# A change to a kernel

A Trainium2 kernel in raw Bass. Each change is traced through the code before it is run; then its result is given, and at the end why.

## The inputs

From the reference program:

~~~python
D_MODEL = 1024
BATCH = 1
SEQ = 512
DEPTH = 2
DEC_BATCH = 8
DEC_SEQ = 1
PAST_LEN = 1024
PAGE_SIZE = 128
SB_HEADS = 8
SB_HEAD_DIM = 64
D_SB = SB_HEADS * SB_HEAD_DIM
Q_BLOCK = 128
SB_BIAS_INIT = -7.0
POOL_WINDOWS = (2, 4, 8, 16)
N_POOL_GROUPS = len(POOL_WINDOWS)
D_POOL = D_MODEL // 2
POOL_GD = D_POOL // N_POOL_GROUPS
POOL_HIST = max(POOL_WINDOWS) - 1
D_CONV = D_MODEL
CONV_WIDTH = 31
CONV_HIST = CONV_WIDTH - 1
N_EXPERT_GROUPS = 4
EXPERTS_PER_GROUP = 4
N_EXPERTS = N_EXPERT_GROUPS * EXPERTS_PER_GROUP
TOP_K_IN_GROUP = 2
D_EXPERT = D_MODEL // 2
D_PLE = 256
N_AB_LAYERS = (DEPTH + 1) // 2
N_C_LAYERS = DEPTH // 2
EPS = 1e-6
kernel_name = 'stickbreak_pool_conformer_hmoe_decoder_step'
~~~

The reference program's inputs, by name, type and shape:

~~~text
x_prompt: float32 [1, 512, 1024]
x_sample: float32 [8, 1, 1024]
p_prompt: float32 [2, 1, 512, 256]
p_sample: float32 [2, 8, 1, 256]
cache_k: float32 [1, 80, 128, 8, 64]
cache_v: float32 [1, 80, 128, 8, 64]
state_pool: float32 [1, 8, 15, 512]
state_conv: float32 [1, 8, 30, 1024]
page_table: int32 [8, 8]
norm_mix: float32 [2, 1024]
norm_ffn: float32 [2, 1024]
norm_final: float32 [1024]
w_in_ab: float32 [1, 1024, 2048]
sb_bias: float32 [1, 8]
w_pool: float32 [1, 4, 128, 128]
pool_scale: float32 [1, 512]
w_out_ab: float32 [1, 1024, 1024]
w_in_c: float32 [1, 1024, 2048]
w_dw: float32 [1, 31, 1024]
b_dw: float32 [1, 1024]
ln_g_c: float32 [1, 1024]
ln_b_c: float32 [1, 1024]
w_out_c: float32 [1, 1024, 1024]
w_rg: float32 [2, 1024, 4]
b_rg: float32 [2, 4]
w_re: float32 [2, 1024, 16]
b_re: float32 [2, 16]
w_gate_e: float32 [2, 16, 1024, 512]
w_up_e: float32 [2, 16, 1024, 512]
w_down_e: float32 [2, 16, 512, 1024]
w_ple: float32 [2, 256, 1024]
w_ple_gate: float32 [2, 1024, 1024]
b_ple_gate: float32 [2, 1024]
g_ple_gate: float32 [2, 1024]
~~~

## The kernel

This version passes the check below. Parts that the changes do not touch are left out, as marked.

~~~python
from contextlib import ExitStack
import concourse.bass as bass
from concourse import mybir
ALU = mybir.AluOpType
ACT = mybir.ActivationFunctionType
F32 = mybir.dt.float32
R32 = mybir.dt.float32r
I32 = mybir.dt.int32
AX = mybir.AxisListType.X
P = 128
D = 1024
KT = D // P
TP, TS = 512, 8
T = TP + TS
HALF = T // 2
RT, NRT = 104, 5
SBH, DH = 8, 64
PAGES, PAGE = 8, 128
KEYS = 8
PIECES = 4
SUB = PAGE // KEYS
N_PHYS = 80
DPOOL, PW = 512, (2, 4, 8, 16)
# ... lines 24 to 38 left out
PAD = 16
# ... lines 40 to 43 left out
MULT = 1.0 / D
G_MIX, G_FFN, G_FIN, B_DW, LN_G, LN_B, B_PG, G_PG, P_SC = 0, 16, 32, 40, 48, 56, 64, 80, 96
# ... lines 46 to 61 left out
UNITS, FIRST_EXPERT = unit_plan()
UNIT = {u: n for n, u in enumerate(UNITS)}
# ... lines 64 to 72 left out
def dense_plan():
    order = [("x", i, "dve") for i in range(5)] + [("params", 0, "dve")]
    def norm(i):
        order.append(("norm", i, "act"))
    def moe(layer):
        order.append(("logits", layer, "dve"))
        order.extend(("rows", (layer, i), "act") for i in range(NRT))
        order.append(("rank", layer, "dve"))
        order.append(("table", layer, "dve"))
        order.extend(("combine", (layer, d), "dve") for d in range(KT))
    def ple(layer):
        order.extend(("pT", (layer, i), "act") for i in range(2))
        for m in range(KT):
            order.append(("pgate", (layer, m), "act"))
# ... lines 87 to 94 stand in the diff
    moe(0)
    norm(2)
    ple(0)
    norm(3)
    order += [("chist", i, "dve") for i in range(2)]
    for m in range(KT):
        order += [("cg", m, "act"), ("ca", m, "dve")]
    order += [("crow", 0, "act"), ("csrow", 0, "act")]
    order += [("conv", m, "act") for m in range(CONV_DVE, KT)]
    order += [("mean", 0, "act"), ("var", 0, "act")]
    order += [("woutc", m, "dve") for m in range(KT)]
# ... lines 106 to 112 left out
    for n, (name, i, engine) in enumerate(order):
# ... lines 114 to 116 left out
JOBS = dense_plan()
BY_NUMBER = sorted(JOBS.values())
def decoder_step(nc, a, out):
    with ExitStack() as ctx:
        def sb(name, shape, dt=F32):
            return ctx.enter_context(nc.sbuf_tensor(name, shape, dt))
# ... lines 123 to 127 left out
        def sem(name):
            return ctx.enter_context(nc.semaphore(name))
# ... lines 130 to 132 left out
        ps = ctx.enter_context(nc.psum_tensor("ps", [P, 8, 512], F32))
        ps_flat = ps[:].rearrange("p a b -> p (a b)")
# ... lines 135 to 144 left out
        before = sb("before", [P, P])
# ... lines 146 to 150 left out
        one = sb("one", [P, 1])
        sbb = sb("sbb", [P, SBH])
# ... lines 153 to 161 left out
        after = sb("after", [P, P])
# ... lines 163 to 187 left out
        kT = ar(4, T)
        v_tok = ar(NRT, 512)
        up = ar(4, PAD + T)
# ... lines 191 to 194 left out
        k_tok = ar(NRT, 512)
# ... lines 196 to 199 left out
        qbc = ar(2, 512)
        zz = ar(TS, KEYS, SBH)
        zl = ar(TS, KEYS, SBH)
        zr = qbc.rearrange("p a (b f h) -> p (a b) f h", b=TS, f=KEYS)[:, 0:TS]
# ... lines 204 to 264 left out
        s_kused = sem("s_kused")
        s_filled = sem("s_filled")
        s_drained = {"act": sem("s_drained_act"), "dve": sem("s_drained_dve")}
# ... lines 268 to 278 left out
        s_qbc = [sem(f"s_qbc{i}") for i in range(2)]
        s_kq = sem("s_kq")
        s_hist, s_upz, s_cuz = sem("s_hist"), sem("s_upz"), sem("s_cuz")
        s_kout, s_vout = sem("s_kout"), sem("s_vout")
        s_cs, s_turned, s_own = sem("s_cs"), sem("s_turned"), sem("s_own")
        s_zf, s_zs, s_ab, s_ln = sem("s_zf"), sem("s_zs"), sem("s_ab"), sem("s_ln")
        s_sp, s_spm, s_cf, s_dd = sem("s_sp"), sem("s_spm"), sem("s_cf"), sem("s_dd")
        s_we, s_wm, s_pv, s_ot = sem("s_we"), sem("s_wm"), sem("s_pv"), sem("s_ot")
        s_zv, s_za, s_zw, s_vo = sem("s_zv"), sem("s_za"), sem("s_zw"), sem("s_vo")
# ... lines 288 to 314 left out
        def unit(n):
            return slots[SLOT[n]][0][:]
# ... lines 317 to 324 left out
        def drain_wait(eng, name, i):
            n = JOBS[(name, i)][0]
            eng.wait_ge(s_filled, n + 1)
            return slot(n)
# ... lines 329 to 333 left out
        def unit_wait(eng, n):
            if is_cache(UNITS[n]):
                eng.wait_ge(s_cland[SLOT[n]], 16 * landed_count(n))
            else:
                eng.wait_ge(s_wland[SLOT[n]], 16 * landed_count(n))
        def h_wait(eng, upd, k):
            if upd == "x":
                eng.wait_ge(s_drained["dve"], JOBS[("x", 4)][2])
            elif upd[:3] == "ple":
                eng.wait_ge(s_h, 8 * int(upd[3]) + k + 1)
            else:
                job = ("combine", (int(upd[3]), k)) if upd[:3] == "moe" else (upd, k)
                eng.wait_ge(s_drained["dve"], JOBS[job][2])
# ... lines 347 to 352 left out
        def used_wait(eng, n):
            u = UNITS[n]
            if u[0] == "k":
                eng.wait_ge(s_kused, u[1] + 1)
# ... lines 357 to 360 left out
            else:
# ... lines 362 to 365 left out
                eng.wait_ge(s_filled, JOBS[last][0] + 1)
# ... lines 367 to 379 left out
        def _(sp):
            def free_wait(n):
                if unit_before(n) is not None:
                    used_wait(sp, unit_before(n))
            def load(n):
# ... lines 385 to 387 left out
                sp.dma_start(dst, src).then_inc(s_wland[SLOT[n]], 16)
            x_src = a["x_prompt"][0].rearrange("(i p) d -> p i d", p=P)
            sp.dma_start(x_tok[:, :, 0:D // 2], x_src[:, :, 0:D // 2]).then_inc(s_in, 16)
            sp.dma_start(x_tok[:, :, D // 2:D], x_src[:, :, D // 2:D]).then_inc(s_rest, 16)
            sp.dma_start(x_smp, a["x_sample"][:, 0, :]).then_inc(s_rest, 16)
            for g in range(PAGES):
                sp.dma_start(page_of[SUB * g:SUB * g + SUB, :], a["page_table"][:, g].partition_broadcast(SUB),
                             allow_slow_non_contiguous=True).then_inc(s_pt, 16)
            load(0)
# ... lines 397 to 403 stand in the diff
            sp.dma_start(out["pool_sample"][0, :, HIST - 1, :], q_row[:, 1, :]).then_inc(s_kout, 16)
            sp.wait_ge(s_drained["dve"], JOBS[("urow", 0)][2])
            sp.dma_start(out["pool_prompt"][0, 0], u_row).then_inc(s_kout, 16)
            sp.wait_ge(s_drained["act"], JOBS[("v", 2)][2])
            sp.dma_start(out["v_prompt"][0, 0].rearrange("(i p) h d -> p i (h d)", p=P), v_tok[:, 0:4, :]).then_inc(s_vout, 16)
            sp.dma_start(out["v_sample"][0, :, 0].rearrange("b h d -> b (h d)"), v_tok[0:TS, 4, :]).then_inc(s_vout, 16)
            load(UNIT[("w_out_ab", 0)])
            load(UNIT[("w_out_ab", 1)])
            for layer in range(2):
# ... lines 413 to 422 left out
                def expert_load(n, w, e):
                    sp.dma_start(*expert_part(w, e, n % RING)).then_inc(s_wland[SLOT[n]], 16)
# ... lines 425 to 429 left out
                def load_step_in_loop(e0, e):
                    n = u0 + 3 * e0 - 1
                    for i, (w, x, kind) in enumerate(((gate, e, "gate"), (upw, e, "up"), (down, e - 1, "down"))):
                        sp.wait_ge(s_hused, half_units(kind, layer, x - 2))
# ... lines 434 to 445 left out
                sp.wait_ge(s_tab, 2 * layer + 2)
                more = sp.value_load(flag[0:1, 0:1], min_val=0, max_val=1)
                with sp.If(more > 0):
                    with sp.Fori(0, EXTRA) as n:
                        column = sp.value_load(extra[0:1, 0, bass.ds(n, 1)], min_val=0, max_val=NE * BLK - 1)
                        with sp.If(column > 0):
                            e = sp.value_load(extra[0:1, 1, bass.ds(n, 1)], min_val=0, max_val=NE - 1)
                            sp.wait_ge(ov[layer]["eused"], n + 1)
                            for s, w in enumerate((gate, upw, down)):
                                sp.dma_start(*expert_part(w, e, s)).then_inc(ov[layer]["land"], 16)
                            sp.wait_ge(ov[layer]["eused"], n + 2)
                            sp.sem_inc(ov[layer]["spdone"], 1)
# ... lines 458 to 460 left out
        def _(pool):
# ... lines 462 to 469 left out
            def link(ins):
                steps[0] += 1
                ins.then_inc(s_pool, 1)
                pool.wait_ge(s_pool, steps[0])
# ... lines 474 to 490 left out
            def load_cache(kind, b):
                n = UNIT[(kind, b)]
                if unit_before(n) is not None:
                    used_wait(pool, unit_before(n))
                pool.indirect_dma_start(unit(n), None, cache[kind],
                                        bass.IndirectOffsetOnAxis(ap=cache_row[:, b:b + 1], axis=0),
                                        bounds_check=last_cache_row, oob_is_err=False).then_inc(s_cland[SLOT[n]], 16)
            pool.wait_ge(s_rows, 1)
            load_cache("k", 0)
            load_cache("k", 1)
            stored(pool.dma_start(out["pool_sample"][0, :, 0:HIST - 1, :], a["state_pool"][0, :, 1:HIST, :]))
            stored(pool.dma_start(out["conv_sample"][0, :, 0:CHIST - 1, :], a["state_conv"][0, :, 1:CHIST, :]))
            pool.wait_ge(s_filled, JOBS[("params", 0)][0] + 1)
            pool.memset(up[:, :, 0:PAD], 0.0).then_inc(s_upz, 1)
            pool.dma_start(hist_rows, a["state_pool"][0].rearrange("b r c -> (b r) c")).then_inc(s_hist, 16)
# ... lines 506 to 538 stand in the diff
                    ins = pool.affine_select(out=buf[:, at:at + P], in_=buf[:, at:at + P], compare_op=ALU.is_gt,
                                             fill=0.0, base=0, pattern=[[1, P]], channel_multiplier=-1)
                return ins
            def mask_weights(h):
                pool.wait_ge(s_we, h + 1)
                mask(zs[:, h % 2, :]).then_inc(s_wm, 1)
            for h in range(SBH):
                if h:
# ... lines 547 to 554 stand in the diff
            for layer in range(2):
                routed = 2 * layer
                h_wait(pool, "wout" if layer == 0 else "woutc", KT - 1)
                pool.dma_start(wr[:, :, 0:NG], a["w_rg"][layer].rearrange("(k p) c -> p k c", p=P)).then_inc(s_rin, 16)
                pool.dma_start(wr[:, :, NG:20], a["w_re"][layer].rearrange("(k p) c -> p k c", p=P)).then_inc(s_rin, 16)
# ... lines 560 to 565 left out
                link(pool.iota(vals, [[T, 2], [RT, NRT]], base=1, channel_multiplier=1,
# ... lines 567 to 617 left out
                pool.wait_ge(s_filled, JOBS[("combine", (layer, KT - 1))][0] + 1)
                pool.dma_start(p_tok, a["p_prompt"][layer, 0].rearrange("(i p) c -> p i c", p=P)).then_inc(s_pin[0], 16)
                pool.dma_start(p_smp, a["p_sample"][layer, :, 0, :]).then_inc(s_pin[1], 16)
                if layer == 0:
# ... lines 622 to 626 left out
                    pool.wait_ge(s_drained["act"], JOBS[("csrow", 0)][2])
# ... lines 628 to 630 left out
            for i in range(5):
                pool.wait_ge(s_drained["act"], JOBS[("y", i)][2])
# ... lines 633 to 639 left out
        def _(act):
            steps = [0]
            def link(ins):
                steps[0] += 1
                ins.then_inc(s_act, 1)
                act.wait_ge(s_act, steps[0])
# ... lines 646 to 651 left out
            act.dma_start(sbb[:], a["sb_bias"][0].partition_broadcast(P)).then_inc(s_in2, 16)
            act.dma_start(wpool[:], a["w_pool"][0].rearrange("g c d -> c g d")).then_inc(s_in2, 16)
            def copy_out(name, i, dst, src_of):
                s = drain_wait(act, name, i)
                nc.scalar.activation(dst, src_of(s), ACT.Copy).then_inc(s_drained["act"], 1)
            def halves(s):
                return s[:, :, 0:HALF]
            def square(q, k, src):
                if k >= 2:
                    act.wait_ge(s_sqadd, 8 * q + k - 1)
                nc.scalar.activation(sq[:, k % 2, 0:T], src[:, k, :], ACT.Square).then_inc(s_sq, 1)
            def norm(i, upd, squared=0):
# ... lines 664 to 666 left out
                s = drain_wait(act, "norm", i)
                nc.scalar.activation(rms[:].rearrange("p (a b) -> p a b", a=2), halves(s), ACT.Sqrt,
                                     bias=eps[:], scale=MULT).then_inc(s_drained["act"], 1)
            act.wait_ge(s_const, 1)
            norm(0, "x")
            two = lambda t: t.rearrange("p (a b) -> p a b", a=2)
# ... lines 673 to 687 stand in the diff
            def weights(h):
                act.wait_ge(s_dd, h + 1)
                nc.scalar.activation(zs[:, h % 2, :], zs[:, h % 2, :], ACT.Exp).then_inc(s_we, 1)
            for h in range(SBH):
                zb, eb = zs[:, h % 2, :], ex[:, h % 2, :]
                act.wait_ge(s_zf, h + 1)
# ... lines 694 to 707 stand in the diff
            for layer in range(2):
                if layer:
                    norm(4, "woutc")
                for i in range(NRT):
                    s = drain_wait(act, "rows", (layer, i))
# ... lines 713 to 718 left out
                    act.wait_ge(s_drained["act"], JOBS[("rows", (layer, i))][2])
                    act.dma_start(x_rows[layer][i * RT:(i + 1) * RT, :], xr[:, par, :]).then_inc(s_xr[par], 16)
                for n in range(2):
                    act.wait_ge(s_ri, 2 * layer + n + 1)
                    v = rs[:, 0, :] if n == 0 else rs[:, 1, 0:NRT]
                    nc.scalar.activation(v, v, ACT.Exp).then_inc(s_ro, 1)
                u0 = FIRST_EXPERT[layer]
                def high_part(hu0, j, free=True):
# ... lines 727 to 732 left out
                    nc.scalar.activation(high[hu0 % 4], unit(n)[:, at:at + HU], ACT.Copy).then_inc(s_hi, 1)
# ... lines 734 to 743 left out
                def expert_step(e0, j, last=False, base=NE * layer):
# ... lines 745 to 750 left out
                    nc.scalar.activation(sil, ps[:, 0, :], ACT.Silu).then_inc(s_sil, 1)
# ... lines 752 to 763 left out
                act.wait_ge(s_filled, JOBS[("rows", (layer, NRT - 1))][0] + 1)
                high_part(0, 0, free=False)
                high_part(1, 0, free=False)
                act.wait_ge(s_filled, JOBS[("table", layer)][0] + 1)
# ... lines 768 to 783 left out
                with act.If(more > 0):
                    with act.Fori(0, EXTRA) as n:
                        column = act.value_load(extra[0:1, 0, bass.ds(n, 1)], min_val=0, max_val=NE * BLK - 1)
                        with act.If(column > 0):
# ... lines 788 to 791 left out
                            nc.scalar.activation(sil, ps[:, 0, :], ACT.Silu).then_inc(o["sil"], 1)
# ... lines 793 to 796 left out
                s = drain_wait(act, "pT", (layer, 0))
                nc.scalar.activation(pT[:, :, 0:TP], s, ACT.Copy).then_inc(s_drained["act"], 1)
                s = drain_wait(act, "pT", (layer, 1))
                nc.scalar.activation(pT[:, :, TP:T], s[:, 0, 0:16].rearrange("p (k c) -> p k c", k=2),
                                     ACT.Copy).then_inc(s_drained["act"], 1)
                for m in range(KT):
                    s = drain_wait(act, "pgate", (layer, m))
                    if 8 * layer + m >= 2:
                        act.wait_ge(s_sig, 8 * layer + m - 1)
                    nc.scalar.activation(two(sig[:, m % 2, :]), halves(s), ACT.Sigmoid,
                                         bias=prm[:, B_PG + 8 * layer + m:B_PG + 8 * layer + m + 1]
# ... lines 808 to 814 left out
                for m in range(KT):
                    s = drain_wait(act, "cg", m)
                    if m >= 2:
                        act.wait_ge(s_cu, m - 1)
                    nc.scalar.activation(two(csig[:, m % 2, :]), halves(s), ACT.Sigmoid).then_inc(s_drained["act"], 1)
# ... lines 820 to 822 left out
                for m in range(CONV_DVE, KT):
                    for c in range(CW):
                        if n >= 4:
                            act.wait_ge(s_dused, n - 3)
                        nc.scalar.activation(diag[:, n % 4, :], ident[:], ACT.Copy,
                                             scale=wdw[:, m, c:c + 1]).then_inc(s_diag, 1)
                        n += 1
                    s = drain_wait(act, "conv", m)
                    nc.scalar.activation(acc[:, m, 0:TP], s[:, 0, :], ACT.Identity,
                                         bias=prm[:, B_DW + m:B_DW + m + 1], scale=1.0).then_inc(s_drained["act"], 1)
                s = drain_wait(act, "mean", 0)
                nc.scalar.activation(two(rms[:]), halves(s), ACT.Copy, scale=MULT).then_inc(s_drained["act"], 1)
# ... lines 835 to 837 left out
                s = drain_wait(act, "var", 0)
                nc.scalar.activation(two(rms[:]), halves(s), ACT.Sqrt, bias=eps[:], scale=MULT).then_inc(s_drained["act"], 1)
                for k in range(KT):
                    act.wait_ge(s_lnx, k + 1)
                    nc.scalar.activation(xnT[:, k, :], acc[:, k, :], ACT.Silu, bias=prm[:, LN_B + k:LN_B + k + 1],
                                         scale=prm[:, LN_G + k:LN_G + k + 1]).then_inc(s_silu, 1)
# ... lines 844 to 850 left out
        def _(dve):
            steps = [0]
            v = nc.vector
            def link(ins):
                steps[0] += 1
                ins.then_inc(s_dve, 1)
                dve.wait_ge(s_dve, steps[0])
            def halves(s):
                return s[:, :, 0:HALF]
            def two(t):
                return t.rearrange("p (a b) -> p a b", a=2)
# ... lines 862 to 868 left out
            def norm(i, upd, gain, added=0):
                for k in range(added, KT):
                    add_square(i + (i > 3), k)
                dve.wait_ge(s_drained["act"], JOBS[("norm", i)][2])
                link(v.reciprocal(rstd[:], rms[:]))
                for k in range(KT):
                    h_wait(dve, upd, k)
                    v.scalar_tensor_tensor(xnT[:, k, :], hT[:, k, :], prm[:, gain + k:gain + k + 1], rstd[:],
                                           ALU.mult, ALU.mult).then_inc(s_xn, 1)
# ... lines 878 to 881 left out
            v.tensor_tensor(cache_row[:], cache_row[:], part_of[:].broadcast_to([P, TS]), ALU.add).then_inc(s_rows, 1)
            for i in range(4):
                s = drain_wait(dve, "x", i)
                v.tensor_copy(hT[:, 2 * i:2 * i + 2, 0:TP], s).then_inc(s_drained["dve"], 1)
            s = drain_wait(dve, "x", 4)
            v.tensor_copy(hT[:, :, TP:T], s[:, 0, 0:KT * TS].rearrange("p (k c) -> p k c", k=KT)
                          ).then_inc(s_drained["dve"], 1)
            s = drain_wait(dve, "params", 0)
# ... lines 890 to 893 left out
            for g, w in enumerate(PW):
                link(v.tensor_scalar(cfix[:, g, :], cfix[:, g, :], float(w), None, ALU.min))
            link(v.reciprocal(cfix[:], cfix[:]))
            for g, w in enumerate(PW):
                link(v.tensor_scalar(cfix[:, g, :], cfix[:, g, :], float(w), None, ALU.mult))
# ... lines 899 to 913 stand in the diff
                    dst = sq[:, level % 2, :]
                    at = 2 * width - 1
                    link(v.tensor_tensor(dst[:, at:528], src[:, at:528], src[:, at - width:528 - width], ALU.add))
                    src, width = dst, 2 * width
                link(v.tensor_tensor(src[:, PAD:PAD + 16], src[:, PAD:PAD + 16], cfix[:, g, :], ALU.mult))
                link(v.tensor_copy(hist[:, g, :, HIST], up[:, g, PAD + TP:PAD + T]))
                link(v.scalar_tensor_tensor(up[:, g, PAD:PAD + TP], src[:, PAD:PAD + TP], 1.0 / w,
                                            up[:, g, PAD:PAD + TP], ALU.mult, ALU.subtract))
# ... lines 922 to 975 stand in the diff
                zb, eb = zs[:, h % 2, :], ex[:, h % 2, :]
                dve.wait_ge(s_zs, h + 1)
                if h >= 2:
                    dve.wait_ge(s_cf, h - 1)
# ... lines 980 to 985 stand in the diff
                zb = zs[:, h % 2, :]
                dve.wait_ge(s_cf, h + 1)
                v.tensor_tensor(zb, zb, cstick, ALU.subtract).then_inc(s_dd, 1)
            def attend_out(p):
                dve.wait_ge(s_pv, 2 * p + 2)
                v.tensor_copy(xnT[:, p, 0:TP], ps[:, 6, :]).then_inc(s_ot, 1)
            def sample_out(b):
                dve.wait_ge(s_vused, b + 1)
                if b >= 2:
                    dve.wait_ge(s_turned, b - 1)
# ... lines 996 to 1006 stand in the diff
            own = ps_flat[:, 1280:1280 + 4 * TS * SBH].rearrange("p (j b h) -> p j b h", j=4, b=TS)
            for j in range(4):
                v.tensor_copy(xnT[0:64, j, TP:T], own[0:64, j, :, 2 * j])
                ins = v.tensor_copy(xnT[64:P, j, TP:T], own[64:P, j, :, 2 * j + 1])
            ins.then_inc(s_own, 1)
            for m in range(4):
                s = drain_wait(dve, "poolproj", m)
                v.tensor_scalar(two(xnT[:, 4 + m, :]), halves(s), prm[:, P_SC + m:P_SC + m + 1], None, ALU.mult
                                ).then_inc(s_drained["dve"], 1)
            def add_to_h(name, i, m):
                s = drain_wait(dve, name, i)
                v.tensor_tensor(two(hT[:, m, :]), two(hT[:, m, :]), halves(s), ALU.add).then_inc(s_drained["dve"], 1)
# ... lines 1019 to 1023 left out
            for layer in range(2):
# ... lines 1025 to 1029 left out
                s = drain_wait(dve, "logits", layer)
                v.tensor_tensor(lg, s[0:RT, 0, 0:100].rearrange("p (i c) -> p i c", c=20),
                                br.unsqueeze(1).broadcast_to([RT, NRT, 20]), ALU.add).then_inc(s_drained["dve"], 1)
                dve.wait_ge(s_drained["dve"], JOBS[("logits", layer)][2])
# ... lines 1034 to 1044 left out
                v.tensor_tensor(r20(0), gl, b4(r5(2)), ALU.subtract).then_inc(s_ri, 1)
# ... lines 1046 to 1053 left out
                v.tensor_tensor(rs[:, 1, 0:NRT], r5(10), r5(6), ALU.subtract).then_inc(s_ri, 1)
# ... lines 1055 to 1058 left out
                v.tensor_tensor(cnt, f16(m1), f16(m2), ALU.add).then_inc(s_cnt, 1)
                s = drain_wait(dve, "rank", layer)
# ... lines 1061 to 1068 left out
                dve.sem_inc(s_drained["dve"], 1)
# ... lines 1070 to 1088 left out
                s = drain_wait(dve, "table", layer)
# ... lines 1090 to 1097 left out
                dve.sem_inc(s_drained["dve"], 1)
                dve.sem_inc(s_tab, 1)
                u0 = FIRST_EXPERT[layer]
                def low_part(hu0, j):
# ... lines 1102 to 1105 left out
                    v.tensor_tensor(w_lo, w, high[hu0 % 4].bitcast(F32), ALU.subtract).then_inc(s_lo, 1)
                def turn_tokens(e, base=NE * layer):
                    dve.wait_ge(s_xt, base + e + 1)
                    v.tensor_tensor(xgT_lo, ps[:, 6:8, :].rearrange("p a (k c) -> p (a k) c", c=CAP),
                                    xgT_r.bitcast(F32), ALU.subtract).then_inc(s_xtl, 1)
                def hidden(e, base=NE * layer):
                    dve.wait_ge(s_hused, half_units("up", layer, e))
                    dve.wait_ge(s_sil, base + e + 1)
                    v.tensor_tensor(hid, sil, ps[:, 1, :], ALU.mult).then_inc(s_hid, 1)
                def expert_step(e0, j, last=False, base=NE * layer):
# ... lines 1116 to 1127 left out
                    v.tensor_tensor(hidT_lo, ps[:, 4, :].rearrange("p (k c) -> p k c", c=CAP),
                                    hidT_r.bitcast(F32), ALU.subtract).then_inc(s_htl, 1)
# ... lines 1130 to 1161 left out
                with dve.If(more > 0):
                    with dve.Fori(0, EXTRA) as n:
                        column = dve.value_load(extra[0:1, 0, bass.ds(n, 1)], min_val=0, max_val=NE * BLK - 1)
                        with dve.If(column > 0):
                            dve.wait_ge(o["sil"], n + 1)
                            v.tensor_tensor(hid, sil, ps[:, 1, :], ALU.mult).then_inc(o["hid"], 1)
# ... lines 1168 to 1170 left out
                for i in range(NRT):
                    dve.wait_ge(s_yg[i], 16 * (layer + 1))
                    link(v.tensor_scalar(yg[:, i, 0:D], yg[:, i, 0:D], wts[:, 0, i:i + 1], None, ALU.mult))
                    v.scalar_tensor_tensor(yg[:, i, 0:D], yg[:, i, D:2 * D], wts[:, 1, i:i + 1], yg[:, i, 0:D],
                                           ALU.mult, ALU.add).then_inc(s_yc, 1)
                for d in range(KT):
                    s = drain_wait(dve, "combine", (layer, d))
# ... lines 1178 to 1183 left out
                for m in range(KT):
                    s = drain_wait(dve, "pvalue", (layer, m))
                    dve.wait_ge(s_drained["act"], JOBS[("pgate", (layer, m))][2])
                    v.tensor_tensor(two(gv[:, m % 2, :]), two(sig[:, m % 2, :]), halves(s), ALU.mult
                                    ).then_inc(s_drained["dve"], 1)
                    dve.wait_ge(s_drained["dve"], JOBS[("pvalue", (layer, m))][2])
                    dve.sem_inc(s_sig, 1)
                    v.tensor_tensor(hT[:, m, :], hT[:, m, :], gv[:, m % 2, :], ALU.add).then_inc(s_h, 1)
# ... lines 1192 to 1196 left out
                for i in range(2):
                    s = drain_wait(dve, "chist", i)
# ... lines 1199 to 1213 left out
                for m in range(KT):
                    s = drain_wait(dve, "ca", m)
                    dve.wait_ge(s_drained["act"], JOBS[("cg", m)][2])
# ... lines 1217 to 1222 left out
                    dve.wait_ge(s_drained["dve"], JOBS[("ca", m)][2])
                    dve.sem_inc(s_cu, 1)
# ... lines 1225 to 1233 left out
                dve.sem_inc(s_acc, 1)
                dve.wait_ge(s_drained["act"], JOBS[("mean", 0)][2])
                for k in range(KT):
                    v.tensor_tensor(acc[:, k, :], acc[:, k, :], rms[:], ALU.subtract).then_inc(s_xc, 1)
# ... lines 1238 to 1240 left out
                dve.wait_ge(s_drained["act"], JOBS[("var", 0)][2])
                link(v.reciprocal(rstd[:], rms[:]))
                for k in range(KT):
                    v.tensor_tensor(acc[:, k, :], acc[:, k, :], rstd[:], ALU.mult).then_inc(s_lnx, 1)
# ... lines 1245 to 1250 left out
        def _(pe):
            mm = nc.tensor.matmul
# ... lines 1253 to 1295 left out
            def project(name, c, wait=None):
                n = UNIT[("w_in_ab", c)]
                unit_wait(pe, n)
# ... lines 1299 to 1302 left out
            pe.wait_ge(s_drained["act"], JOBS[("q", 3)][2])
            for m in range(4):
                ins = tr(s[0:TS, 0, m * P:(m + 1) * P], qT[:, m, TP:T], P)
            filled(ins)
            project("k", 1)
# ... lines 1308 to 1314 stand in the diff
                    for m in range(4):
                        ins = tr(s[0:rows, b, m * P:(m + 1) * P], kT[:, m, t * P:t * P + rows], P)
# ... lines 1317 to 1323 stand in the diff
            s = fill_wait(pe, "urow", 0)
            pe.wait_ge(s_hist, 16)
            for m in range(4):
                tr(s[0:HIST, 0, m * P:(m + 1) * P], up[:, m, PAD + TP - HIST:PAD + TP], P)
                ins = tr(s[:, 1, m * 120:(m + 1) * 120], hist_rows[:, m * P:(m + 1) * P], 120)
            filled(ins)
            n = UNIT[("w_in_ab", 2)]
            unit_wait(pe, n)
# ... lines 1332 to 1353 left out
            def sticks(h):
# ... lines 1355 to 1357 left out
                sp = ex[:, h % 2, :]
                for kb in range(4):
                    for src in range(kb, 4):
                        off = (src - kb) * P
                        width = TP - src * P
# ... lines 1363 to 1376 left out
            def sample_values(b):
                n = UNIT[("v", b)]
                unit_wait(pe, n)
                if b:
                    pe.wait_ge(s_vo, b)
                else:
                    pe.wait_ge(s_zw, 2)
                rows = unit(n).rearrange("p (f c) -> p f c", f=KEYS)
                for f in range(KEYS):
                    ins = mm(ps[0:SBH, 7, :], zz[:, b, f, :], rows[:, f, :], start=(f == 0), stop=(f == KEYS - 1))
                ins.then_inc(s_vused, 1)
            def turn_sample(b):
                pe.wait_ge(s_vo, b + 1)
                for j in range(4):
                    col = 1280 + (j * TS + b) * SBH
# ... lines 1392 to 1408 stand in the diff
            pe.wait_ge(s_zs, SBH)
            pe.wait_ge(s_own, 1)
            for m in range(4):
                channels("poolproj", m, wpool[:, m:m + 1, :], 1, src=up[:, m:m + 1, PAD:PAD + T])
            for c in range(2):
                n = UNIT[("w_out_ab", c)]
                unit_wait(pe, n)
                for m in range(4):
                    channels("wout", 4 * c + m, w_view(n)[:, :, m * P:(m + 1) * P], KT,
                             wait=(lambda k: pe.wait_ge(s_drained["dve"], JOBS[("poolproj", 3)][2]) if k == 4 else
                                   pe.wait_ge(s_own, 1)) if not c and not m else None)
            square_sums("norm", 1)
            for layer in range(2):
# ... lines 1422 to 1519 left out
                with pe.If(more > 0):
                    pe.wait_ge(s_y, NE * (layer + 1))
                    pe.wait_ge(s_hused, NHU * (layer + 1))
                    pe.sem_inc(o["eused"], 1)
# ... lines 1524 to 1668 left out
~~~

## The check

Each version is built for the chip and then run in the instruction-level simulator with its race detector on. The run must end, and the outputs must be finite and agree with the reference within bounds. A version can fail by a data race, a semaphore race, a deadlock, NaN or inf, wrong values, a read of memory that it has not written, or a refusal by the build. The simulator fills memory that was never written with NaN and refuses most reads of bytes that still belong to an earlier tile.

## Change 1, to the kernel above

~~~diff
--- before.py
+++ after.py
@@ -87,8 +87,8 @@
             order.append(("pvalue", (layer, m), "dve"))
     norm(0)
     order += [("q", m, "act") for m in range(4)] + [("qrow", 0, "act")]
-    order += [("k", m, "dve") for m in range(4)] + [("krow", i, "dve") for i in range(3)]
-    order += [("u", m, "dve") for m in range(4)] + [("srow", 0, "act"), ("urow", 0, "dve")]
+    order += [("k", m, "act") for m in range(4)] + [("krow", i, "act") for i in range(3)]
+    order += [("u", m, "act") for m in range(4)] + [("srow", 0, "act"), ("urow", 0, "dve")]
     order += [("v", i, "act") for i in range(3)]
     order += [("poolproj", m, "dve") for m in range(4)] + [("wout", m, "dve") for m in range(KT)]
     norm(1)
@@ -397,7 +397,7 @@
             sp.wait_ge(s_in2, 16 * 12)
             for n in range(1, 4):
                 load(n)
-            sp.wait_ge(s_drained["dve"], JOBS[("krow", 2)][2])
+            sp.wait_ge(s_drained["act"], JOBS[("krow", 2)][2])
             sp.dma_start(out["k_prompt"][0, 0].rearrange("(i p) h d -> p i (h d)", p=P), k_tok[:, 0:4, :]).then_inc(s_kout, 16)
             sp.dma_start(out["k_sample"][0, :, 0].rearrange("b h d -> b (h d)"), k_tok[0:TS, 4, :]).then_inc(s_kout, 16)
             sp.wait_ge(s_drained["act"], JOBS[("srow", 0)][2])
@@ -506,33 +506,23 @@
             load_cache("k", 2)
             def load_query(b):
                 if b >= 2:
-                    pool.wait_ge(s_kq, PIECES * (b - 1))
+                    pool.wait_ge(s_kq, b - 1)
                 pool.dma_start(qbc[:, b % 2, :], q_rows[b].partition_broadcast(P)).then_inc(s_qbc[b % 2], 16)
             pool.wait_ge(s_drained["act"], JOBS[("qrow", 0)][2])
             pool.dma_start(q_rows, q_row[:, 0, :]).then_inc(s_qrow, 16)
             pool.wait_ge(s_qrow, 16)
             load_query(0)
             load_query(1)
-            for b in range(TS):
-                n = UNIT[("k", b)]
-                unit_wait(pool, n)
-                pool.wait_ge(s_qbc[b % 2], 16 * (b // 2 + 1))
-                for piece in range(PIECES):
-                    width = KEYS // PIECES
-                    keys = unit(n).rearrange("p (f c) -> p f c", f=KEYS)[:, piece * width:(piece + 1) * width, :]
-                    pool.tensor_tensor(keys, keys, qbc[:, b % 2, :].unsqueeze(1).broadcast_to([P, width, 512]),
-                                       ALU.mult).then_inc(s_kq, 1)
-                if b + 2 < TS:
-                    load_query(b + 2)
-                if 1 <= b <= 5:
-                    load_cache("k", b + 2)
+            for b in range(6):
+                load_query(b + 2)
+                if b <= 4:
+                    load_cache("k", b + 3)
+                if b == 2:
+                    load_cache("v", 0)
                 if b == 4:
-                    load_cache("v", 0)
-                if b == 6:
                     load_cache("v", 1)
-                    load_cache("v", 3)
-            for b in (4, 5, 2):
-                load_cache("v", b)
+            load_cache("v", 3)
+            load_cache("v", 2)
             diag_at = (0, 512, 1024, 896)
             def mask(buf):
                 for n, at in enumerate(diag_at):
@@ -547,8 +537,10 @@
                     mask_weights(h - 1)
                 pool.wait_ge(s_sp, h + 1)
                 mask(ex[:, h % 2, :]).then_inc(s_spm, 1)
-                if h == 2 or h == 4:
-                    load_cache("v", 5 + h // 2)
+                if h < 2:
+                    load_cache("v", 4 + h)
+                if h == 3 or h == 4:
+                    load_cache("v", 3 + h)
             mask_weights(SBH - 1)
             pool.wait_ge(s_out, 16 * n_out[0])
             pool.wait_ge(s_vout, 32)
@@ -673,15 +665,19 @@
             for m in range(4):
                 copy_out("q", m, two(qT[:, m, :]), halves)
             copy_out("qrow", 0, q_row[:, 0, :], lambda s: s[0:TS, 0, :])
+            for m in range(4):
+                copy_out("k", m, two(kT[:, m, :]), halves)
+            for i in range(2):
+                copy_out("krow", i, k_tok[:, 2 * i:2 * i + 2, :], lambda s: s)
+            copy_out("krow", 2, k_tok[0:TS, 4, :], lambda s: s[0:TS, 0, :])
+            for m in range(4):
+                copy_out("u", m, two(up[:, m, PAD:PAD + T]), halves)
             copy_out("srow", 0, q_row[:, 1, :], lambda s: s[0:TS, 0, :])
             for i in range(2):
                 copy_out("v", i, v_tok[:, 2 * i:2 * i + 2, :], lambda s: s)
+            copy_out("v", 2, v_tok[0:TS, 4, :], lambda s: s[0:TS, 0, :])
             flat = lambda t: t.rearrange("p b g h -> p (b g h)")
             act.preload_act_table_set("natural_log_exp_and_others")
-            act.wait_ge(s_za, 1)
-            link(nc.scalar.activation(flat(zl), flat(zl), ACT.Exp))
-            nc.scalar.activation(flat(zl), flat(zl), ACT.Ln, bias=one[:], scale=1.0).then_inc(s_zw, 1)
-            copy_out("v", 2, v_tok[0:TS, 4, :], lambda s: s[0:TS, 0, :])
             act.wait_ge(s_pooled, 1)
             act.wait_ge(s_kout, 64)
             z = ps_flat[:, 0:1280]
@@ -694,14 +690,18 @@
                 if h >= 2:
                     act.wait_ge(s_pv, h - 1)
                 nc.scalar.activation(zb, z, ACT.Identity, bias=sbb[:, h:h + 1], scale=DH ** -0.5).then_inc(s_zs, 1)
-                if not h:
-                    act.wait_ge(s_za, 2)
-                    nc.scalar.activation(flat(zz), flat(zz), ACT.Exp).then_inc(s_zw, 1)
                 act.wait_ge(s_ab, h + 1)
                 link(nc.scalar.activation(eb, eb, ACT.Exp))
                 nc.scalar.activation(eb, eb, ACT.Ln, bias=one[:], scale=1.0).then_inc(s_ln, 1)
                 if h:
                     weights(h - 1)
+                if h == 0:
+                    act.wait_ge(s_za, 1)
+                    link(nc.scalar.activation(flat(zl), flat(zl), ACT.Exp))
+                    nc.scalar.activation(flat(zl), flat(zl), ACT.Ln, bias=one[:], scale=1.0).then_inc(s_zw, 1)
+                if h == 1:
+                    act.wait_ge(s_za, 2)
+                    nc.scalar.activation(flat(zz), flat(zz), ACT.Exp).then_inc(s_zw, 1)
             weights(SBH - 1)
             act.wait_ge(s_vout, 32)
             norm(1, "wout")
@@ -899,15 +899,14 @@
             norm(0, "x", G_MIX)
             def sum_keys(b):
                 n = UNIT[("k", b)]
-                dve.wait_ge(s_kq, PIECES * (b + 1))
+                unit_wait(dve, n)
+                dve.wait_ge(s_qbc[b % 2], 16 * (b // 2 + 1))
+                keys = unit(n).rearrange("p (f c) -> p f c", f=KEYS)
+                v.tensor_tensor(keys, keys, qbc[:, b % 2, :].unsqueeze(1).broadcast_to([P, KEYS, 512]),
+                                ALU.mult).then_inc(s_kq, 1)
+                dve.wait_ge(s_kq, b + 1)
                 v.tensor_reduce(zz[:, b, :, :].rearrange("p f h -> p (f h)"),
                                 unit(n).rearrange("p (f c) -> p f c", c=DH), AX, ALU.add).then_inc(s_kused, 1)
-            def drain_k(m):
-                s = drain_wait(dve, "k", m)
-                v.tensor_copy(two(kT[:, m, :]), halves(s)).then_inc(s_drained["dve"], 1)
-            def drain_u(m):
-                s = drain_wait(dve, "u", m)
-                v.tensor_copy(two(up[:, m, PAD:PAD + T]), halves(s)).then_inc(s_drained["dve"], 1)
             def pool_group(g, w):
                 src, width = up[:, g, :], 1
                 for level in range(g + 1):
@@ -922,54 +921,41 @@
                 link(v.tensor_reduce(rstd[:, 8 * g:8 * g + 8], hist[:, g, :, HIST + 1 - w:], AX, ALU.add))
                 link(v.scalar_tensor_tensor(up[:, g, PAD + TP:PAD + T], rstd[:, 8 * g:8 * g + 8], 1.0 / w,
                                             up[:, g, PAD + TP:PAD + T], ALU.mult, ALU.subtract))
-            drain_k(0)
-            drain_k(1)
-            drain_k(2)
-            sum_keys(0)
-            drain_k(3)
-            for i in range(3):
-                s = drain_wait(dve, "krow", i)
-                if i < 2:
-                    v.tensor_copy(k_tok[:, 2 * i:2 * i + 2, :], s).then_inc(s_drained["dve"], 1)
-                else:
-                    v.tensor_copy(k_tok[0:TS, 4, :], s[0:TS, 0, :]).then_inc(s_drained["dve"], 1)
-            sum_keys(1)
-            drain_u(0)
-            sum_keys(2)
-            drain_u(1)
-            drain_u(2)
-            sum_keys(3)
-            drain_u(3)
+            for b in range(5):
+                sum_keys(b)
             s = drain_wait(dve, "urow", 0)
             dve.wait_ge(s_upz, 1)
             v.tensor_copy(u_row, s[0:HIST, 0, :])
             v.tensor_copy(hist[:, :, :, 0:HIST], s[:, 1, 0:480].rearrange("p (g b r) -> p g b r", g=4, b=TS)
                           ).then_inc(s_drained["dve"], 1)
             dve.wait_ge(s_drained["dve"], JOBS[("urow", 0)][2])
-            pool_group(0, PW[0])
-            pool_group(1, PW[1])
-            sum_keys(4)
-            pool_group(2, PW[2])
-            pool_group(3, PW[3])
+            dve.wait_ge(s_drained["act"], JOBS[("u", 3)][2])
+            for g, w in enumerate(PW):
+                pool_group(g, w)
             dve.sem_inc(s_pooled, 1)
-            for b in range(5, TS):
-                sum_keys(b)
+            sum_keys(5)
+            sum_keys(6)
             flat = lambda t: t.rearrange("p b f h -> p (b f h)")
             by_head = lambda t: t.rearrange("p b f h -> p (b f) h")
-            dve.wait_ge(s_kused, TS)
-            link(v.scalar_tensor_tensor(by_head(zz), by_head(zz), DH ** -0.5,
-                                        sbb[:].unsqueeze(1).broadcast_to([P, TS * KEYS, SBH]), ALU.mult, ALU.add))
-            v.scalar_tensor_tensor(flat(zl), flat(zz), -1.0, flat(zz), ALU.mult, ALU.min).then_inc(s_za, 1)
-            dve.wait_ge(s_zw, 1)
-            link(v.scalar_tensor_tensor(flat(zl), flat(zz), 0.0, flat(zl), ALU.max, ALU.add))
-            link(v.tensor_copy(zr[:, :, KEYS - 1, :], zl[:, :, KEYS - 1, :]))
-            for f in range(KEYS - 2, -1, -1):
-                link(v.tensor_tensor(zr[:, :, f, :], zr[:, :, f + 1, :], zl[:, :, f, :], ALU.add))
-            dve.sem_inc(s_zv, 1)
-            link(v.tensor_tensor(flat(zz), flat(zz), flat(zr), ALU.subtract))
-            dve.wait_ge(s_cs, 1)
-            later = ps_flat[:, 2816:2816 + TS * SBH].rearrange("p (b h) -> p b h", b=TS)
-            v.tensor_tensor(zz, zz, later.unsqueeze(2).broadcast_to([P, TS, KEYS, SBH]), ALU.subtract).then_inc(s_za, 1)
+            def sample_logits():
+                sum_keys(SBH - 1)
+                dve.wait_ge(s_kused, TS)
+                link(v.scalar_tensor_tensor(by_head(zz), by_head(zz), DH ** -0.5,
+                                            sbb[:].unsqueeze(1).broadcast_to([P, TS * KEYS, SBH]), ALU.mult, ALU.add))
+                v.scalar_tensor_tensor(flat(zl), flat(zz), -1.0, flat(zz), ALU.mult, ALU.min).then_inc(s_za, 1)
+            def sample_sticks():
+                dve.wait_ge(s_zw, 1)
+                link(v.scalar_tensor_tensor(flat(zl), flat(zz), 0.0, flat(zl), ALU.max, ALU.add))
+                link(v.tensor_copy(zr[:, :, KEYS - 1, :], zl[:, :, KEYS - 1, :]))
+                for f in range(KEYS - 2, -1, -1):
+                    link(v.tensor_tensor(zr[:, :, f, :], zr[:, :, f + 1, :], zl[:, :, f, :], ALU.add))
+                dve.sem_inc(s_zv, 1)
+                link(v.tensor_tensor(flat(zz), flat(zz), flat(zr), ALU.subtract))
+            def sample_weights():
+                dve.wait_ge(s_cs, 1)
+                later = ps[:, 7, 0:TS * SBH].rearrange("p (b h) -> p b h", b=TS)
+                v.tensor_tensor(zz, zz, later.unsqueeze(2).broadcast_to([P, TS, KEYS, SBH]), ALU.subtract
+                                ).then_inc(s_za, 1)
             dve.wait_ge(s_kout, 64)
             cstick = ps_flat[:, 1536:1536 + 1280]
             def attend_front(h):
@@ -980,6 +966,8 @@
                 v.scalar_tensor_tensor(eb, zb, -1.0, zb, ALU.mult, ALU.min).then_inc(s_ab, 1)
                 if h:
                     attend_back(h - 1)
+                else:
+                    sample_logits()
                 dve.wait_ge(s_ln, h + 1)
                 v.scalar_tensor_tensor(eb, zb, 0.0, eb, ALU.max, ALU.add).then_inc(s_sp, 1)
             def attend_back(h):
@@ -996,11 +984,16 @@
                 v.tensor_copy(vo[:, b % 2, :], ps[0:SBH, 7, :]).then_inc(s_vo, 1)
             for h in range(SBH):
                 attend_front(h)
-                if h:
-                    sample_out(h - 1)
+                if h == 0:
+                    sample_sticks()
+                elif h == 1:
+                    sample_weights()
+                else:
+                    sample_out(h - 2)
                 if h >= 3 and h % 2:
                     attend_out((h - 3) // 2)
             attend_back(SBH - 1)
+            sample_out(SBH - 2)
             sample_out(SBH - 1)
             attend_out(3)
             dve.wait_ge(s_turned, TS)
@@ -1308,7 +1301,7 @@
             for i in range(3):
                 s = fill_wait(pe, "krow", i)
                 if not i:
-                    pe.wait_ge(s_drained["dve"], JOBS[("k", 3)][2])
+                    pe.wait_ge(s_drained["act"], JOBS[("k", 3)][2])
                 for b in range(2 if i < 2 else 1):
                     t = 2 * i + b
                     rows = P if t < 4 else TS
@@ -1317,7 +1310,7 @@
                 filled(ins)
             project("u", 3)
             s = fill_wait(pe, "srow", 0)
-            pe.wait_ge(s_drained["dve"], JOBS[("u", 3)][2])
+            pe.wait_ge(s_drained["act"], JOBS[("u", 3)][2])
             for m in range(4):
                 ins = tr(s[0:TS, 0, m * P:(m + 1) * P], up[:, m, PAD + TP:PAD + T], P)
             filled(ins)
@@ -1392,17 +1385,23 @@
                     ins = tr(ps_flat[:, col:col + SBH], vo[:, b % 2, j * P:(j + 1) * P], SBH)
                 ins.then_inc(s_turned, 1)
             scores(0)
-            pe.wait_ge(s_zv, 1)
-            mm(ps_flat[:, 2816:2816 + TS * SBH], after[:], zr[:, :, 0, :], start=True, stop=True).then_inc(s_cs, 1)
             for h in range(SBH):
                 if h + 1 < SBH:
                     scores(h + 1)
                 if h:
-                    turn_sample(h - 1)
                     values(h - 1)
                 sticks(h)
-                sample_values(h)
+                if h == 0:
+                    pe.wait_ge(s_zv, 1)
+                    mm(ps[:, 7, 0:TS * SBH], after[:], zr[:, :, 0, :], start=True, stop=True
+                       ).then_inc(s_cs, 1)
+                else:
+                    sample_values(h - 1)
+                if h >= 2:
+                    turn_sample(h - 2)
+            sample_values(SBH - 1)
             values(SBH - 1)
+            turn_sample(SBH - 2)
             turn_sample(SBH - 1)
             pe.wait_ge(s_dd, SBH)
             pe.wait_ge(s_ot, 4)
~~~

### Trace

1. Hunks in order.
 - `dense_plan`: k, krow and u become "act" jobs; list order and job numbers stay.
 - sp: the k_prompt store waits on `s_drained["act"]`.
 - `load_query` counts by one and the multiplies are removed on pool; cache loads k3..k7 and v0..v6 moved (`s_kq`, `s_cland`, slots).
 - pool head loop: v4, v5 at h=0,1; v6, v7 at h=3,4.
 - act: drains k, krow, u (kT, k_tok, up); v2 moves earlier; the zl and zz passes move into h=0 and h=1.
 - dve: `sum_keys` multiplies itself; the sample attention is split into three functions; `later` moves from column 2816 (bank 5) to bank 7.
 - dve loop: `sample_out` runs one head later.
 - pe: two waits go to act; the cs matmul, `sample_values` and `turn_sample` are delayed.

2. Drain order. Jobs run q, qrow, k, krow, u, srow, urow, v. ACT code drains q0-3, qrow, k0-3, krow0-2, u0-3, srow, v0-2, the list order without urow. DVE drains urow next. Each drain waits `s_filled` n+1. Both shown PE waits and the sp wait now name "act". The helper computing `JOBS[...][2]` is left out, but it receives the engine. These copies read PSUM and write SBUF from ACT, which is legal.

3. Does anything read `up` or `k_tok` too early? `pool_group` follows `dve.wait_ge(s_drained["act"], JOBS[("u", 3)][2])` and `s_upz` 1. PE's reads of `up` for urow finish before `s_filled` covers urow, which DVE awaits before overwriting. The k_tok store waits for krow 2 on act. `s_kout` totals k_prompt 16, k_sample 16, pool_sample 16, pool_prompt 16 = 64, matching both waits. Closed.

4. `sum_keys(b)`. DVE waits for the landed unit and `16 * (b // 2 + 1)` on `s_qbc[b % 2]`, multiplies in place [P,8,512], increments `s_kq`, waits b+1, then reduces and increments `s_kused`. The Trainium skill says a same-engine read after write needs a semaphore; this wait supplies it. Query 2 waits `s_kq` 1, after multiply 0; query 7 waits 6, after multiply 5. Each parity thus has one DMA in flight. Both inputs are full-height SBUF tensors from partition 0. Closed.

5. Can pool's loads stall DVE? b=0: query 2, k3. b=1: query 3, k4. b=2: query 4, k5, v0. b=3: query 5, k6. b=4: query 6, k7, v1. b=5: query 7. Then v3, v2. The slot plan is left out, so the bound comes from the earlier order.
 - v0 was loaded before multiply 5, so a k predecessor is at most k4. Now DVE can finish 0..4 with queries to 4 and k3, k4 already issued before v0.
 - v1 was loaded before multiply 7, so at most k6. Query 6 and k6 are issued before v1, and `sum_keys(6)` needs no later pool action. `sum_keys(5)` comes after pooling, which waits for urow, u and `s_upz`.
 - v3 may follow at most k6, and v2 may follow k7. It is consumed in `attend_front(0)` after `s_zs` 1, ahead of any mask by pool.

6. v6 and v7. The old v6 load came after the mask of head 2, when PE could reach at most `sample_values(2)`. The new one comes after the mask of head 3, when PE can also reach `sample_values(2)`: `s_wm` 3 and `s_spm` 4 are given. That closes v6. The old v7 could have followed v4; the new one at h=4 can follow at most v3, since PE's last use of a v unit at h=4 is `sample_values(3)`. A predecessor of v4 would hang, but the plan is not printed, and nothing printed shows such a slot reuse. This stays a residual risk.

7. Head 0 by hand.
 - PE: scores(0), scores(1), then sticks(0).
 - ACT: `s_zs` 1, waits `s_ab` 1.
 - DVE: `s_ab` 1, `sample_logits` gives `s_za` 1, waits `s_ln` 1. ACT gives `s_ln` 1 without needing `s_za`, then waits `s_za` 1 and gives `s_zw` 1.
 - DVE: `s_sp` 1, `sample_sticks` takes `s_zw` 1 and gives `s_zv` 1.
 - Pool masks head 0; PE finishes sticks(0), takes `s_zv` 1, gives `s_cs` 1.

8. Head 1. DVE gives `s_ab` 2, runs `attend_back(0)` (`s_dd` 1), takes `s_ln` 2, gives `s_sp` 2, then `sample_weights` takes `s_cs` 1 and gives `s_za` 2. ACT gives `s_we` 1 before waiting `s_za` 2, so pool proceeds. ACT gives `s_zw` 2; PE reaches `sample_values(0)` after values(0) and sticks(1) and takes it. No cycle.

9. A middle trip, h=4. PE: scores(5), values(3), sticks(4), `sample_values(3)` needs `s_vo` 3, from `sample_out(2)` in DVE h=4. That needs `s_vused` 3 (PE h=3) and `s_turned` 1 (PE h=2). `turn_sample(2)` needs `s_vo` 3. `attend_out(0)` at DVE h=3 needs `s_pv` 2, from PE h=2.

10. The tail. After `attend_back(7)`, `sample_out(6)` needs `s_vused` 7 (PE h=7) and `s_turned` 5 (turn_sample(4), PE h=6), giving `s_vo` 7. PE runs `sample_values(7)` and values(7), then `turn_sample(6)`. `sample_out(7)` needs `s_vused` 8 and `s_turned` 6 (PE h=7). `turn_sample(7)` takes `s_vo` 8. It ends.

11. Bank 7. Could the cs matmul hit an undrained job? It waits `s_zv` 1, which follows `s_zw` 1, which follows all ACT copies through v2; urow was drained by DVE earlier. `sample_values(0)` overwrites bank 7 only after `s_zw` 2, which follows `s_za` 2, the completion of DVE's read of `later`. `start=True` on cs, and again at f=0, resets the written bits. Later trips wait `s_vo`. Closed.

12. Bank 2. `own` (1280..1535) shares it with z (1024..1279), so turn_sample may run beside ACT's read of the next z. The Trainium skill calls a same-bank, same-quadrant overlap a collision. Before the change, `scores(h + 1)` followed by `turn_sample(h - 1)` had the same exposure against that read. The order inside scores is left out. The change creates no new pair of accesses there, though this is not proof of hardware safety.

13. Arena aliasing. zl and zr now live into heads 0 and 1, beside ex and zs. `zr` aliases `qbc`; it is written after `s_kused` 8, when all queries are consumed. Whether ex overlaps qbc or zl cannot be settled, as those lines are left out. The zz writes now start straight after norm(0), but only once `s_qbc` has landed, hence after qrow was drained.

14. Weighing. Every printed dependency closes, with no certain fault. The riskiest new access is the cs result in bank 7, closed by `pe.wait_ge(s_zv, 1)` before it and `pe.wait_ge(s_zw, 2)` after it. What remains is v7's unseen predecessor and arena overlap. The forecast is a pass.

Verdict before the run: it passes the check (chance of passing: 79 in 100).

### Result

The version failed with a data race.

~~~text
PsumBankConflict: PSUM bank conflict (core 0): PE WRITE(ps) and the earlier Activation READ(ps) both use PSUM bank 2, partitions 0-31, and nothing orders them: the earlier instruction is Activation instruction #56 and engine PE is only synchronized with Activation instructions through #55.
Prior Instruction I-1078 : ACT Activation wait:S[s_pv]>=2 out=[dt.float32@arena_set+10144:[[16100, 128], [1, 1280]]] in=[dt.float32@ps_set:[[4096, 128], [1, 1280]], dt.float32@sbb_set+3:[[8, 128], [1, 1]], 0.125, 0] func=ActivationFunctionType.Identity  update:S[s_zs]++1
Current Instruction I-4720 :  PE Matmult wait:S[s_vo]>=1 out=[dt.float32@ps_set+1280:[[4096, 128], [1, 8]]] in=[dt.float32@ident_set:[[128, 8], [1, 8]], dt.float32@arena_set+13984:[[16100, 8], [1, 128]]] start_tensor_calc=True stop_tensor_calc=True is_transpose=True tile_size=(32, 128) tile_position=(0, 0) 
~~~

## Trying a fix

The PE write that waits `s_vo` 1 is `turn_sample(0)`, in PE trip 2; the Activation read that waits `s_pv` 2 is the read of `z` for head 3. `z` ends at column 1279 and `own` starts at 1280, both in bank 2. ACT's head h + 1 waits `s_pv` h, given by `values(h - 1)`. The old trip ran the turn ahead of `values(h - 1)`, so that wait kept the read behind it. The change put `turn_sample(h - 2)` after `sticks(h)`, when `values(h - 1)` has already released the read; step 12 missed this lost order. The repair must restore it: turning before `values(h - 1)` needs no new semaphore. The tail's turns follow the last `z` read, which `s_vo` orders, so they stay.

~~~diff
--- before.py
+++ after.py
@@ -1389,4 +1389,6 @@
                 if h + 1 < SBH:
                     scores(h + 1)
+                if h >= 2:
+                    turn_sample(h - 2)
                 if h:
                     values(h - 1)
@@ -1398,6 +1400,4 @@
                 else:
                     sample_values(h - 1)
-                if h >= 2:
-                    turn_sample(h - 2)
             sample_values(SBH - 1)
             values(SBH - 1)
~~~

ACT's next `z` read now waits for a `values` call issued after the turn, and the turn's `s_vo` follows `s_zs` h + 1, so both sides are ordered. No count changes. In trip h the turn needs `sample_out(h - 2)`, which needs `sample_values(h - 2)` and `sticks(h - 1)`, both from earlier trips, so no cycle appears. The unseen slot predecessors of v6 and v7 could still hide a second fault, but a pass is likely. Chance of passing: 87 in 100.

The patched version passed the check.

The run bears the cure out: the race is gone and no second fault appeared, though the patched version was not run on a chip. The order comes from PE's queue together with ACT's existing wait on `s_pv`. It gives up an overlap: `values(h - 1)` and `sticks(h)` now queue behind `s_vo` h - 1, which DVE gives after `attend_front(h)`. That `sticks` gives `s_cf` and `values` gives `s_pv` rests on left-out lines.

## Why change 1 failed

The deciding rule is the message's: PE and ACT may not use one bank in the same 32-partition quadrant unordered. The Trainium skill's PSUM page agrees: overlap there raises `PSUM_COLLISION`, even at disjoint columns, and readers mostly get wrong data. A chip would be harmed whenever the two overlap in time; not run.

The trace in hindsight. Step 12 went wrong. It found the right bank and pair, then said that `scores(h + 1)` followed by `turn_sample(h - 1)` "had the same exposure". It never placed `values(h - 1)` in the order, nor ACT's `act.wait_ge(s_pv, h - 1)`, though both are printed. Its "The change creates no new pair of accesses there" hides the point: the pair was ordered before and is unordered after.

Step 9 counted `s_vo` and `s_turned` for progress only, and did not ask which `s_zs` value they prove.

Step 14's "Every printed dependency closes" is therefore false. The residual risks in steps 6 and 13, v7's slot and arena overlap, are not faults of the patched version under this check, since it keeps those loads and buffers as the change left them and it passed.

To carry over. When a PE write is moved past the matmul whose semaphore releases another engine's PSUM access, list what shares the write's bank and quadrant and check whether that semaphore was what kept the write ahead of the access, even where the columns are disjoint.
